# Conditioned transformer stack with neighbourhood attention, expert mixture and four attention layers

A Trainium2 kernel in raw Bass, and a series of changes to it. Each change is traced through the code, then its result is given.

The kernel keeps a 256-token activation `xT` on chip and streams weights through a ring of three slots, where SP loads a chunk into `slot(n)` once `used` shows that PE has finished with the chunk three places earlier. PE writes projections, scores and expert outputs into eight PSUM banks; ACT evaluates exponentials, logarithms and SiLU, DVE does masks, gating and residual updates, and Pool sums the modulation products of each layer into `ada_sum`. A neighbourhood-attention part and a 32-expert loop come first, then four layers, each with eight head pairs, an output projection, eleven gate-up steps and eight down steps. The loops over a layer's pairs, gate-up steps and down steps go through `steps`, which runs three steps per round and passes the round `r` to a body that builds it into its semaphore thresholds. All order between engines comes from explicit `wait_ge` counts on named semaphores.

## The inputs

The reference program's inputs, by name, type and shape:

~~~text
x: float32 [1, 256, 1024]
c: float32 [1, 1024]
ctx: float32 [1, 256, 1024]
c_ctx: float32 [1024]
w_ada: float32 [1, 1024, 6144]
b_ada: float32 [1, 6144]
norm1: float32 [1, 1024]
norm2: float32 [1, 1024]
w_in: float32 [1, 1024, 2560]
w_fourier: float32 [1, 256, 256]
w_conv: float32 [1, 3, 256]
rpb: float32 [1, 8, 15, 31]
w_out: float32 [1, 1024, 1024]
w_rg: float32 [1, 1024, 4]
b_rg: float32 [1, 4]
w_re: float32 [1, 1024, 32]
b_re: float32 [1, 32]
w_gate: float32 [1, 32, 1024, 512]
w_up: float32 [1, 32, 1024, 512]
w_down: float32 [1, 32, 512, 1024]
norm_final: float32 [1024]
c_2: float32 [1, 1024]
ada_w_2: float32 [4, 1024, 6144]
ada_b_2: float32 [4, 6144]
norm_gain_2: float32 [4, 2, 1024]
ffn_w_gate_2: float32 [4, 1024, 2816]
ffn_w_up_2: float32 [4, 1024, 2816]
ffn_w_down_2: float32 [4, 2816, 1024]
sb_w_in_2: float32 [2, 1024, 3072]
sb_w_out_2: float32 [2, 1024, 1024]
moba_w_in_2: float32 [1, 1024, 3072]
moba_qk_gain_2: float32 [1, 2, 64]
moba_w_out_2: float32 [1, 1024, 1024]
swa_w_in_2: float32 [1, 1024, 1280]
swa_qk_gain_2: float32 [1, 2, 64]
swa_sinks_2: float32 [1, 16]
swa_w_out_2: float32 [1, 1024, 1024]
~~~

## The kernel

This version passes the check below. Parts that the changes do not touch are left out, as marked.

~~~python
from contextlib import ExitStack
import numpy as np
import concourse.bass as bass
from concourse import mybir
F32 = mybir.dt.float32
ALU = mybir.AluOpType
ACT = mybir.ActivationFunctionType
AX = mybir.AxisListType
P = 128
D = 1024
KT = D // P
T = 256
TT = T // P
HD = 64
SCALE = HD ** -0.5
EPS = 1e-6
NEG = -1e30
GRID_W, NA_KW, NA_KH = 64, 16, 8
NA_HEADS = 8
NA_PAIRS = NA_HEADS // 2
PAIRS = D // (2 * HD)
G, EG = 4, 8
E = G * EG
FE = 512
FT_E = FE // P
DFF = 2816
FT = DFF // P
GU = FT // 2
MODS = 6 * KT
RING = 3
SLOT = 4096
TRI = 3 * P
LAYERS = 4
R_EXP1, R_EXP2 = 8, 25
KINDS = ("sb", "moba", "swa", "sb")
CONST = {}
# ... lines 37 to 42 left out
N_CONST = _at
VEC = {}
# ... lines 45 to 50 left out
N_VEC = _at
N_HEAD = 4
PHASES = (
    [("ada_head", N_HEAD, SLOT), ("mix", 2, SLOT), ("na", 3 * NA_PAIRS, SLOT), ("out_0", 2, SLOT), ("moe", 3 * E, SLOT)]
    + [ph for i in range(LAYERS) for ph in
       ((f"pair_{i}", PAIRS, 3 * KT * P), (f"out_{i + 1}", 2, SLOT), (f"gu_{i}", GU, SLOT), (f"down_{i}", KT, FT * P))]
)
FIRST = {}
# ... lines 59 to 62 left out
def build(nc, ins, out, subs=2 + 2 * LAYERS):
# ... lines 64 to 66 left out
    with ctx:
        def sb(name, shape):
            return ctx.enter_context(nc.sbuf_tensor(name, shape, F32))
        def sem(name):
            return ctx.enter_context(nc.semaphore(name))
# ... lines 72 to 101 left out
        bank = [ctx.enter_context(nc.psum_tensor(f"bank{i}", [P, 512], F32)) for i in range(8)]
# ... lines 103 to 112 left out
        def cst(name, lo=0, n=None):
            a, b = CONST[name]
            return const[:, a + lo:(a + lo + n) if n else b]
        def vc(name, lo=0, n=None):
            a, b = VEC[name]
            return vec[:, a + lo:(a + lo + n) if n else b]
# ... lines 119 to 122 left out
        ada_prod, ada_half, ada_quarter, ada_summed = (sem(n) for n in ("ada_prod", "ada_half", "ada_quarter", "ada_summed"))
        silu_done, mods_done, mods_step, mods_ready = (sem(n) for n in ("silu_done", "mods_done", "mods_step", "mods_ready"))
        sq_ready, ssq_done, ln_ms, rinv_ready, xn_ready, h_ready = (
            sem(n) for n in ("sq_ready", "ssq_done", "ln_ms", "rinv_ready", "xn_ready", "h_ready"))
        y_done, x_done = sem("y_done"), sem("x_done")
        bias_masked = sem("bias_masked")
        mix_proj, mix_act, mix_dve, dft_pe, dft_act = (sem(n) for n in ("mix_proj", "mix_act", "mix_dve", "dft_pe", "dft_act"))
        na = {n: sem("na_" + n) for n in (
            "qk_proj", "qk_ready", "v_ready", "scores", "s_ready", "mx", "m_ready", "e_ready", "rs", "p_ready",
            "t_done", "pt_act", "pt_dve", "o_done", "o_ready", "ada_done", "ada_ready")}
        sk = {n: sem("sb_" + n) for n in (
            "qk_proj", "qk_ready", "v_ready", "scores", "zm_ready", "abs", "exp", "ln", "sp_ready", "suffix",
            "w_ready", "a_ready", "o_done", "o_ready")}
        sf = {n: sem("sf_" + n) for n in (
            "qk_proj", "raw", "ssum", "ln", "rinv", "qn_ready", "rope", "rot", "qr_ready", "v_ready", "scores",
            "s_ready", "mx", "m_ready", "sink_in", "sink_e", "e_ready", "den", "rs", "p_ready", "t_done", "pt_act", "pt_dve",
            "o_done", "o_ready")}
        route_done, route_act, route_step, comb_done, comb_ready = (
            sem(n) for n in ("route_done", "route_act", "route_step", "comb_done", "comb_ready"))
        comb_sel, comb_bc, moe_gu, moe_silu, moe_mul, moe_hid = (
            sem(n) for n in ("comb_sel", "comb_bc", "moe_gu", "moe_silu", "moe_mul", "moe_hid"))
        zeroed = sem("zeroed")
        ffn_silu, ffn_hid = sem("ffn_silu"), sem("ffn_hid")
        stored = sem("stored")
        block = ctx.enter_context(nc.Block())
        def slot(n):
            return ring[n % RING]
        def wait_chunk(eng, n, r=0):
            eng.wait_ge(landed[n % RING], 16 * (n // RING + 1) + 16 * r)
        def wait_used(eng, n, r=0):
            eng.wait_ge(used[n % RING], n // RING + 1 + r)
        def steps(eng, lo, hi, body):
            rounds = (hi - lo) // RING
            if rounds >= 2:
                with eng.Fori(0, rounds) as r:
                    for s in range(RING):
                        body(lo + s, r)
            else:
                rounds = 0
            for step in range(lo + RING * rounds, hi):
                body(step, 0)
        def norm_bank(e):
            return bank[4 if e == 2 or e > 4 and e % 2 else 3]
        def epoch(layer):
            kind = KINDS[layer] == "sb"
            return PAIRS * sum((KINDS[i] == "sb") == kind for i in range(layer))
        @block.sync
        def _(sp):
            sp.dma_start(vec[:, :], ins["vec"]).then_inc(loaded, 16)
            sp.dma_start(const[:, :], ins["const"]).then_inc(loaded, 16)
            sp.dma_start(ctxT, ins["ctxT"]).then_inc(x_loaded, 16)
            sp.dma_start(xT[:, :, :], ins["xT"]).then_inc(x_loaded, 16)
            for name, count, width in phases:
                n0 = FIRST[name]
                def load(step, r):
                    if n0 + step >= RING:
                        wait_used(sp, n0 + step - RING, r)
                    sp.dma_start(slot(n0 + step)[:, 0:width], ins[name][step + RING * r]).then_inc(landed[(n0 + step) % RING], 16)
                if n0 < RING:
                    for step in range(count):
                        load(step, 0)
                else:
                    steps(sp, 0, count, load)
            sp.wait_ge(x_done, KT * subs)
            if subs == 2:
                sp.wait_ge(h_ready, KT * 4)
            sp.dma_start(out, xT[:, :, :]).then_inc(stored, 16)
            sp.wait_ge(stored, 16)
        @block.gpsimd
        def _(pool):
            pool.dma_start(wf[:, :, :], ins["wf"]).then_inc(side_loaded, 16)
            pool.dma_start(wr[:, :, :], ins["wr"]).then_inc(side_loaded, 16)
            pool.dma_start(bias, ins["bias"]).then_inc(side_loaded, 16)
            pool.wait_ge(side_loaded, 48)
            pool.wait_ge(loaded, 32)
            nc.gpsimd.tensor_tensor(b16, b16, cst("mask_na").unsqueeze(1).broadcast_to([P, TT * NA_HEADS, T]),
                                    ALU.add).then_inc(bias_masked, 1)
            if not layers:
                return
            pool.wait_ge(silu_done, 2)
            chunks = MODS * P // 512
            wait_used(pool, FIRST["out_0"] - RING)
            pool.wait_ge(na["p_ready"], NA_PAIRS)
            for s in range(2):
                pool.dma_start(ada_ring[s][:, :], ins["ada2"][s]).then_inc(ada_landed[s], 16)
            def chunk(c, r, s, more):
                w3 = ada_ring[s][:, :].rearrange("p (k n) -> p k n", k=KT)
                pool.wait_ge(ada_landed[s], 16 * (c // 2 + 1) + 16 * r)
                nc.gpsimd.tensor_tensor(w3, w3, c2silu[:, :].unsqueeze(2).broadcast_to([P, KT, 512]),
                                        ALU.mult).then_inc(ada_prod, 1)
                pool.wait_ge(ada_prod, c + 1 + 2 * r)
                nc.gpsimd.tensor_tensor(w3[:, 0:4, :], w3[:, 0:4, :], w3[:, 4:8, :], ALU.add).then_inc(ada_half, 1)
                pool.wait_ge(ada_half, c + 1 + 2 * r)
                nc.gpsimd.tensor_tensor(w3[:, 0:2, :], w3[:, 0:2, :], w3[:, 2:4, :], ALU.add).then_inc(ada_quarter, 1)
                pool.wait_ge(ada_quarter, c + 1 + 2 * r)
                col = 512 * (c % chunks) + 1024 * r
                nc.gpsimd.tensor_tensor(ada_sum[:, bass.ds(col, 512)], w3[:, 0, :], w3[:, 1, :],
                                        ALU.add).then_inc(ada_summed, 1)
                if more:
                    pool.wait_ge(ada_summed, c + 1 + 2 * r)
                    pool.dma_start(ada_ring[s][:, :], ins["ada2"][c + 2 + 2 * r]).then_inc(ada_landed[s], 16)
            for i in layers:
                if i > 0:
                    pool.wait_ge(mods_done, i)
                with pool.Fori(0, chunks // 2 - 1) as r:
                    for s in range(2):
                        chunk(chunks * i + s, r, s, True)
                for s in range(2):
                    chunk(chunks * (i + 1) - 2 + s, 0, s, i != layers[-1])
        @block.tensor
        def _(pe):
            mm = nc.tensor.matmul
            def norm(e):
                b = norm_bank(e)
                for k in range(KT):
                    pe.wait_ge(sq_ready, KT * e + k + 1)
                    m = mm(b[:, 0:T], cst("ones"), xsq[:, k, :], start=k == 0, stop=k == KT - 1)
                m.then_inc(ssq_done, 1)
            def project(dst, w, lo, h):
                for k in range(KT):
                    m = mm(dst, w[:, k, lo:lo + P], h[:, k, :], start=k == 0, stop=k == KT - 1)
                return m
            def rows(dst, w, lo, n, h):
                for t in range(TT):
                    for k in range(KT):
                        m = mm(dst[:, t, :], h[:, k, t * P:(t + 1) * P], w[:, k, lo:lo + n], start=k == 0, stop=k == KT - 1)
                return m
            def chunk3(n, cols):
                return slot(n)[:, 0:KT * cols].rearrange("p (k n) -> p k n", k=KT)
            def out_proj(name):
                for c in range(2):
                    n = FIRST[name] + c
                    wait_chunk(pe, n)
                    w = chunk3(n, 512)
                    for f in range(4):
                        project(bank[(4 + 4 * c + f) % 8][:, 0:T], w, f * P, mixT).then_inc(y_done if f < 3 else used[n % RING], 1)
            def values(o, h, tiles, cols):
                for i, kt in enumerate(tiles):
                    (a, b), (c, d) = cols(kt)
                    m = mm(o[64 * h:64 * h + 64, a:b], vv[:, kt, 64 * h:64 * h + 64], probT[:, h, c:d],
                           start=i == 0, stop=i == len(tiles) - 1, skip_group_check=True)
                return m
            def tri(kt):
                return ((0, T), (0, T)) if kt == 0 else ((P, T), (T, TRI))
# ... lines 267 to 269 left out
            def ada(n, dst, r=0):
                wait_chunk(pe, n, r)
                w = chunk3(n, 512)
                for f in range(4):
                    for k in range(KT):
                        m = mm(dst[:, 2 * f:2 * f + 2], w[:, k, f * P:(f + 1) * P], cc[:, k, :], start=k == 0, stop=k == KT - 1)
                return m
# ... lines 277 to 316 left out
            def na_pair(j, first, last):
# ... lines 318 to 329 left out
                    v4 = bank[1][:, :].rearrange("p (t n) -> p t n", t=4)
                    rows(v4[:, 0:2, :], w, 2 * P, P, hT)
                    rows(v4[:, 2:4, :], w, 2 * P, P, hcT).then_inc(used[n0 % RING], 1)
                if not first:
                    pe.wait_ge(na["p_ready"], j)
                    for c in range(4):
                        for kt in range(4):
                            m = nc.tensor.transpose(bank[4 + c][:, kt * P:(kt + 1) * P], prob[:, c, kt * P:(kt + 1) * P], cst("ident"))
                    m.then_inc(na["t_done"], 1)
                if not last:
                    pe.wait_ge(na["qk_ready"], j + 1)
                    ada(n0 + 1, bank[2][:, 0:8], r).then_inc(used[(n0 + 1) % RING], 1)
                    ada(n0 + 2, bank[2][:, 8:16], r).then_inc(used[(n0 + 2) % RING], 1)
                if not first:
                    pe.wait_ge(na["pt_act"], j)
                    pe.wait_ge(na["pt_dve"], j)
                    pe.wait_ge(na["v_ready"], j)
                    for h in range(2):
                        m = values(bank[3], h, range(4), lambda kt: ((0, T), (kt * T, (kt + 1) * T)))
                    m.then_inc(na["o_done"], 1)
                if not last:
                    kc = qn[:, 0:T]
                    for h in range(2):
                        hp = slice(64 * h, 64 * h + 64)
                        for q in range(TT):
                            b = bank[4 + 2 * h + q]
                            mm(b[:, 0:T], qk[hp, q * P:(q + 1) * P], qk[hp, T:2 * T], start=True, stop=True)
                            m = mm(b[:, T:2 * T], qk[hp, q * P:(q + 1) * P], kc[hp, :], start=True, stop=True)
                    m.then_inc(na["scores"], 1)
            na_pair(0, True, False)
            with pe.Fori(1, NA_PAIRS) as j:
                na_pair(j, False, False)
            na_pair(NA_PAIRS, False, True)
            pe.wait_ge(na["o_ready"], NA_PAIRS)
            out_proj("out_0")
            if subs > 1:
                norm(2)
                pe.wait_ge(h_ready, KT * 3)
                rows(bank[0][:, 0:TT * (G + E)].rearrange("p (t n) -> p t n", t=TT), wr, 0, G + E, hT).then_inc(route_done, 1)
                pe.wait_ge(comb_done, 1)
                for t in range(TT):
                    m = nc.tensor.transpose(bank[1][0:E, t * P:(t + 1) * P], comb[:, t, :], cst("ident"))
                m.then_inc(route_done, 1)
                pe.wait_ge(zeroed, 1)
                pe.wait_ge(comb_ready, 1)
                for b in range(4, 8):
                    mm(bank[b][:, :], cst("ones"), qr[:, :], start=True, stop=False, skip_group_check=True)
                n0 = FIRST["moe"]
                with pe.Fori(0, E) as e:
                    pe.wait_ge(comb_sel, e + 1)
                    mm(bank[3][:, 0:T], cst("ones")[0:E, :], comb_e[:, :], start=True, stop=True).then_inc(comb_bc, 1)
                    wait_chunk(pe, n0, e)
                    wait_chunk(pe, n0 + 1, e)
                    for f in range(FT_E):
                        if f == 3:
                            pe.wait_ge(moe_hid, 4 * e + 1)
                        m = project(bank[f % 3][:, 0:T], chunk3(n0, 512), f * P, hT)
                        if f == 3:
                            m.then_inc(used[n0 % RING], 1)
                        m = project(bank[f % 3][:, T:2 * T], chunk3(n0 + 1, 512), f * P, hT)
                        m.then_inc(moe_gu if f < 3 else used[(n0 + 1) % RING], 1)
                    wait_chunk(pe, n0 + 2, e)
                    w = slot(n0 + 2)[:, :].rearrange("p (k n) -> p k n", k=FT_E)
                    for k in range(FT_E):
                        pe.wait_ge(moe_hid, 4 * e + k + 1)
                        for d in range(KT):
                            m = mm(bank[4 + d // 2][:, (d % 2) * T:(d % 2 + 1) * T], w[:, k, d * P:(d + 1) * P], hid[:, k, :],
                                   start=False, stop=False, skip_group_check=True)
                    m.then_inc(used[(n0 + 2) % RING], 1)
                norm(3)
            for i in layers:
# ... lines 401 to 403 left out
                for m48 in range(MODS):
                    m = mm(bank[2][:, m48:m48 + 1], ada_sum[:, m48 * P:(m48 + 1) * P], cst("ones", 0, 1), start=True, stop=True)
                m.then_inc(mods_done, 1)
                norm(4 + 2 * i)
                pe.wait_ge(h_ready, KT * (5 + 2 * i))
                n0 = FIRST[f"pair_{i}"]
                base = epoch(i)
                def sb_pair(step, r, first=False, last=False):
                    j = step + RING * r + base
                    n = n0 + step
                    if not last:
                        wait_chunk(pe, n, r)
                        w = chunk3(n, 3 * P)
                        project(bank[0][:, 0:T], w, 0, hT)
                        project(bank[0][:, T:2 * T], w, P, hT).then_inc(sk["qk_proj"], 1)
                    if not first:
                        pe.wait_ge(sk["sp_ready"], j)
                        for h in range(2):
                            sp_ = soft[:, 2 + h, :]
                            mm(bank[6 + h][:, 0:T], cst("suffix"), sp_[:, 0:T], start=True, stop=False, skip_group_check=True)
                            mm(bank[6 + h][:, P:T], cst("ones"), sp_[:, T:TRI], start=False, stop=True, skip_group_check=True)
                            m = mm(bank[6 + h][:, T:TRI], cst("suffix"), sp_[:, T:TRI], start=True, stop=True, skip_group_check=True)
                        m.then_inc(sk["suffix"], 1)
                    if not last:
                        pe.wait_ge(sk["v_ready"], j)
                        rows(bank[1][:, 0:T].rearrange("p (t n) -> p t n", t=TT), w, 2 * P, P, hT).then_inc(used[n % RING], 1)
                    if not first:
                        pe.wait_ge(sk["v_ready"], j)
                        pe.wait_ge(sk["a_ready"], j)
                        for h in range(2):
                            m = values(bank[3], h, range(TT), tri)
                        m.then_inc(sk["o_done"], 1)
                    if not last:
                        pe.wait_ge(sk["qk_ready"], j + 1)
                        for h in range(2):
                            hp = slice(64 * h, 64 * h + 64)
                            mm(bank[4 + h][:, 0:T], qk[hp, T:T + P], qk[hp, 0:T], start=True, stop=True)
                            m = mm(bank[4 + h][:, T:TRI], qk[hp, T + P:2 * T], qk[hp, P:T], start=True, stop=True)
                        m.then_inc(sk["scores"], 1)
                def sf_pair(step, r, first=False, last=False):
                    j = step + RING * r + base
                    n = n0 + step
                    if not last:
                        wait_chunk(pe, n, r)
                        w = chunk3(n, 3 * P)
                        project(bank[0][:, 0:T], w, 0, hT)
                        project(bank[0][:, T:2 * T], w, P, hT).then_inc(sf["qk_proj"], 1)
                        pe.wait_ge(sf["v_ready"], j)
                        rows(bank[1][:, 0:T].rearrange("p (t n) -> p t n", t=TT), w, 2 * P, P, hT).then_inc(used[n % RING], 1)
                        pe.wait_ge(sf["raw"], 2 * j + 2)
                        mm(bank[2][:, :], cst("headones"), xsq[:, 0:2, :], start=True, stop=True).then_inc(sf["ssum"], 1)
                    if not first:
                        pe.wait_ge(sf["p_ready"], j)
                        for h in range(2):
                            for c in range(3):
                                m = nc.tensor.transpose(bank[6 + h][:, c * P:(c + 1) * P], prob[:, h, c * P:(c + 1) * P], cst("ident"))
                        m.then_inc(sf["t_done"], 1)
                    if not last:
                        pe.wait_ge(sf["qn_ready"], 2 * j + 2)
                        mm(bank[2][:, :], cst("rot"), qn[:, :], start=True, stop=True).then_inc(sf["rot"], 1)
                    if not first:
                        pe.wait_ge(sf["v_ready"], j)
                        pe.wait_ge(sf["pt_act"], j)
                        pe.wait_ge(sf["pt_dve"], j)
                        for h in range(2):
                            m = values(bank[3], h, range(TT), tri)
                        m.then_inc(sf["o_done"], 1)
                    if not last:
                        pe.wait_ge(sf["qr_ready"], j + 1)
                        for h in range(2):
                            hp = slice(64 * h, 64 * h + 64)
                            mm(bank[4 + h][:, 0:P], qr[hp, 0:P], qr[hp, T:T + P], start=True, stop=True)
                            m = mm(bank[4 + h][:, P:TRI], qr[hp, P:T], qr[hp, T:2 * T], start=True, stop=True)
                        m.then_inc(sf["scores"], 1)
                pair = sb_pair if KINDS[i] == "sb" else sf_pair
                pair(0, 0, first=True)
                steps(pe, 1, PAIRS, pair)
                pair(PAIRS, 0, last=True)
                pe.wait_ge((sk if KINDS[i] == "sb" else sf)["o_ready"], base + PAIRS)
                out_proj(f"out_{i + 1}")
                if 3 + 2 * i >= subs:
                    break
                norm(5 + 2 * i)
                pe.wait_ge(h_ready, KT * (6 + 2 * i))
                n0 = FIRST[f"gu_{i}"]
                def gate_up(step, r):
                    n = n0 + step
                    s = step % RING
                    wait_chunk(pe, n, r)
                    if step >= RING:
                        pe.wait_ge(ffn_hid, GU * i + step - (RING - 1) + RING * r)
                    w = chunk3(n, 512)
                    for half in range(2):
                        for f in range(2):
                            m = project(bank[2 * s + half][:, f * T:(f + 1) * T], w, half * 2 * P + f * P, hT)
                    m.then_inc(used[n % RING], 1)
                for step in range(RING):
                    gate_up(step, 0)
                steps(pe, RING, GU, gate_up)
                n1 = FIRST[f"down_{i}"]
                pe.wait_ge(ffn_hid, GU * (i + 1))
                def down(step, r):
                    n = n1 + step
                    wait_chunk(pe, n, r)
                    if step >= RING - 1:
                        pe.wait_ge(x_done, KT * (3 + 2 * i) + step - (RING - 1) + RING * r)
                    w = slot(n)[:, 0:FT * P].rearrange("p (k n) -> p k n", k=FT)
                    b = bank[5 + step % RING]
                    for k in range(FT):
                        m = mm(b[:, 0:T], w[:, k, :], hid[:, k, :], start=k == 0, stop=k == FT - 1)
                    m.then_inc(used[n % RING], 1)
                for step in range(2):
                    down(step, 0)
                steps(pe, 2, KT, down)
        @block.scalar
        def _(act):
            A = nc.scalar.activation
            def copy(o, i):
                return nc.scalar.copy(o, i)
            def norm(e, src, ready, out_t, g, shift):
                for k in range(KT):
                    if ready:
                        act.wait_ge(ready[0], ready[1] + (k + 1) * ready[2])
                    A(xsq[:, k, :], src[:, k, :], ACT.Square).then_inc(sq_ready, 1)
                act.wait_ge(ssq_done, e + 1)
                A(lnms, norm_bank(e)[:, 0:T], ACT.Ln, scale=1.0 / D, bias=cst("eps")).then_inc(ln_ms, 1)
                act.wait_ge(ln_ms, e + 1)
                A(rinv[:, :], lnms, ACT.Exp, scale=-0.5).then_inc(rinv_ready, 1)
                for k in range(KT):
                    act.wait_ge(xn_ready, KT * e + k + 1)
                    A(out_t[:, k, :], xn[:, k, :], ACT.Identity, scale=g(k), bias=shift(k)).then_inc(h_ready, 1)
# ... lines 535 to 538 left out
            def gcol(i):
                return lambda k: gain[:, i, k:k + 1]
            def scol(t, lo):
                return lambda k: t[:, lo + k:lo + k + 1]
# ... lines 543 to 558 left out
            def na_pair(j, first, last):
# ... lines 560 to 568 left out
                if not first:
# ... lines 570 to 574 left out
                    act.wait_ge(na["o_done"], j)
                    copy(mixT[:, 1 + j, :], bank[3][:, 0:T]).then_inc(na["o_ready"], 1)
            na_pair(0, True, False)
            with act.Fori(1, NA_PAIRS) as j:
                na_pair(j, False, False)
            na_pair(NA_PAIRS, False, True)
            if subs > 1:
                act.wait_ge(mods_ready, 2)
                norm(2, xT, (x_done, 0, 1), hT, gcol(2), scol(mod, 3 * KT))
                act.wait_ge(route_step, R_EXP1)
                A(rt[:, 4, :, 0:G], rt[:, 0, :, 0:G], ACT.Exp).then_inc(route_act, 1)
                act.wait_ge(route_step, R_EXP2)
                A(small[:, 8, :], small[:, 7, :], ACT.Exp).then_inc(route_act, 1)
                with act.Fori(0, E) as e:
                    for f in range(FT_E):
# ... lines 590 to 593 left out
                        A(gact[f % 3][:, 0, :], bank[f % 3][:, 0:T], ACT.Silu).then_inc(moe_silu, 1)
                norm(3, xT, (x_done, KT, 1), xT, lambda k: vc("normf", k, 1), lambda k: cst("zero"))
            for i in layers:
                if i == 0:
                    ready = (h_ready, KT * 3, 1)
                else:
                    ready = (x_done, KT * (1 + 2 * i), 1)
                act.wait_ge(mods_ready, 3 + i)
                norm(4 + 2 * i, xT, ready, hT, gcol(0), scol(mod, 0))
                base = epoch(i)
                def sb_pair(step, r, first=False, last=False):
                    j = step + RING * r + base
                    lne = prob[:, 0:2, 0:TRI]
                    if not first:
                        act.wait_ge(sk["zm_ready"], j)
                        A(lne, soft[:, 0:2, 0:TRI], ACT.Abs).then_inc(sk["abs"], 1)
                        act.wait_ge(sk["abs"], j)
                        A(lne, lne, ACT.Exp, scale=-1.0).then_inc(sk["exp"], 1)
                        act.wait_ge(sk["exp"], j)
                        A(lne, lne, ACT.Ln, bias=1.0).then_inc(sk["ln"], 1)
                    if not last:
                        act.wait_ge(sk["qk_proj"], j + 1)
                        copy(qk[:, :], bank[0][:, :]).then_inc(sk["qk_ready"], 1)
                    if not first:
                        act.wait_ge(sk["w_ready"], j)
                        A(probT[:, :, 0:TRI], prob[:, 2:4, 0:TRI], ACT.Exp).then_inc(sk["a_ready"], 1)
                        act.wait_ge(sk["o_done"], j)
                        copy(mixT[:, j - 1 - base, :], bank[3][:, 0:T]).then_inc(sk["o_ready"], 1)
                def sf_pair(step, r, first=False, last=False):
                    j = step + RING * r + base
# ... lines 624 to 643 left out
                    if not first:
                        act.wait_ge(sf["t_done"], j)
                        copy(probT[:, 0, 0:TRI], bank[6][:, 0:TRI]).then_inc(sf["pt_act"], 1)
                        act.wait_ge(sf["o_done"], j)
                        copy(mixT[:, j - 1 - base, :], bank[3][:, 0:T]).then_inc(sf["o_ready"], 1)
                pair = sb_pair if KINDS[i] == "sb" else sf_pair
                pair(0, 0, first=True)
                steps(act, 1, PAIRS, pair)
                pair(PAIRS, 0, last=True)
                if 3 + 2 * i >= subs:
                    break
                norm(5 + 2 * i, xT, (x_done, KT * (2 + 2 * i), 1), hT, gcol(2), scol(mod, 3 * KT))
                n0 = FIRST[f"gu_{i}"]
                def silu(step, r):
                    s = step % RING
                    wait_used(act, n0 + step, r)
                    A(gact[s][:, :, :], bank[2 * s][:, :].rearrange("p (t n) -> p t n", t=2), ACT.Silu).then_inc(ffn_silu, 1)
                for step in range(RING):
                    silu(step, 0)
                steps(act, RING, GU, silu)
        @block.vector
        def _(dve):
            V = nc.vector
            count = {}
            def then(ins, s):
                count[s] = count.get(s, 0) + 1
                ins.then_inc(CH[s], 1)
                dve.wait_ge(CH[s], count[s])
            CH = {"mods": mods_step, "route": route_step}
            def normalise(e):
                dve.wait_ge(rinv_ready, e + 1)
                for k in range(KT):
                    V.tensor_tensor(xn[:, k, :], (ctxT if e == 0 else xT)[:, k, :], rinv[:, :], ALU.mult).then_inc(xn_ready, 1)
            def update(c, f, n, a, g):
                if f < 3:
                    dve.wait_ge(y_done, 6 * a + 3 * c + f + 1)
                else:
                    wait_used(dve, n)
                d = 4 * c + f
                V.scalar_tensor_tensor(xT[:, d, :], bank[(4 + d) % 8][:, 0:T], mod[:, g * KT + d:g * KT + d + 1], xT[:, d, :],
                                       ALU.mult, ALU.add).then_inc(x_done, 1)
            for n in range(N_HEAD - RING, N_HEAD):
                wait_used(dve, n)
# ... lines 687 to 705 left out
            def row_softmax_in(k, j):
                dve.wait_ge(k["mx"], j)
                V.tensor_scalar(stat[:, 1, :], stat[:, 0, :], -1.0, None, ALU.mult).then_inc(k["m_ready"], 1)
# ... lines 709 to 748 left out
            if subs > 1:
# ... lines 750 to 752 left out
                R = lambda i, n=E: rt[:, i, :, 0:n]
                S = lambda i: small[:, i, :]
                B = lambda a, n: a.unsqueeze(2).broadcast_to([P, TT, n])
# ... lines 756 to 758 left out
                def first_max(x, mx, eq, idx, hot, n):
                    then(V.tensor_reduce(mx, x, AX.X, ALU.max), "route")
                    then(V.tensor_tensor(eq, x, B(mx, n), ALU.is_equal), "route")
                    then(V.tensor_scalar(eq, eq, -64.0, None, ALU.mult), "route")
                    then(V.tensor_tensor(eq, eq, iota(n), ALU.add), "route")
                    then(V.tensor_reduce(idx, eq, AX.X, ALU.min), "route")
                    then(V.tensor_tensor(hot, eq, B(idx, n), ALU.is_equal), "route")
# ... lines 766 to 791 left out
                with dve.Fori(0, E) as e:
                    V.tensor_scalar(comb_e[:, :], combT[:, :], const[0:E, bass.ds(CONST["ident"][0] + e, 1)], None,
                                    ALU.mult).then_inc(comb_sel, 1)
                    for f in range(FT_E):
                        dve.wait_ge(moe_silu, 4 * e + f + 1)
                        V.tensor_tensor(gact[f % 3][:, 1, :], gact[f % 3][:, 0, :], bank[f % 3][:, T:2 * T], ALU.mult).then_inc(moe_mul, 1)
                        dve.wait_ge(moe_mul, 4 * e + f + 1)
                        if f == 0:
                            dve.wait_ge(comb_bc, e + 1)
                            wait_used(dve, FIRST["moe"] + 2 - RING, e)
                        V.tensor_tensor(hid[:, f, :], gact[f % 3][:, 1, :], bank[3][:, 0:T], ALU.mult).then_inc(moe_hid, 1)
                wait_used(dve, FIRST["moe"] + 3 * E - 1)
                for d in range(KT):
                    V.scalar_tensor_tensor(xT[:, d, :], bank[4 + d // 2][:, (d % 2) * T:(d % 2 + 1) * T],
                                           mod[:, 5 * KT + d:5 * KT + d + 1], xT[:, d, :], ALU.mult, ALU.add).then_inc(x_done, 1)
                normalise(3)
            for i in layers:
                dve.wait_ge(mods_done, 1 + i)
                dve.wait_ge(x_done, KT * (2 + 2 * i))
                then(V.tensor_tensor(mod[:, :], bank[2][:, 0:MODS], vc("b_ada2", MODS * i, MODS), ALU.add), "mods")
                V.scalar_tensor_tensor(gain[:, 0, :], mod[:, KT:2 * KT], 1.0, vc("gains2", 2 * KT * i, KT), ALU.add, ALU.mult)
                V.scalar_tensor_tensor(gain[:, 2, :], mod[:, 4 * KT:5 * KT], 1.0, vc("gains2", 2 * KT * i + KT, KT),
                                       ALU.add, ALU.mult).then_inc(mods_ready, 1)
                normalise(4 + 2 * i)
                n0 = FIRST[f"pair_{i}"]
                base = epoch(i)
                def values(k, step, r, j, first):
                    if not first:
                        dve.wait_ge(k["o_done"], j)
                    wait_used(dve, n0 + step, r)
                    V.tensor_copy(vv[:, 0:2, :], bank[1][:, 0:T].rearrange("p (t n) -> p t n", t=TT)).then_inc(k["v_ready"], 1)
                def sb_pair(step, r, first=False, last=False):
                    j = step + RING * r + base
                    mask = cst("mask_sb")
                    if not first:
                        dve.wait_ge(sk["scores"], j)
                        for h in range(2):
                            m = V.scalar_tensor_tensor(soft[:, h, 0:TRI], bank[4 + h][:, 0:TRI], SCALE, mask, ALU.mult, ALU.add)
                        m.then_inc(sk["zm_ready"], 1)
                        dve.wait_ge(sk["ln"], j)
                        V.scalar_tensor_tensor(soft[:, 2:4, 0:TRI], soft[:, 0:2, 0:TRI], 0.0, prob[:, 0:2, 0:TRI],
                                               ALU.max, ALU.add).then_inc(sk["sp_ready"], 1)
                        dve.wait_ge(sk["suffix"], j)
                        for h in range(2):
                            m = V.tensor_tensor(prob[:, 2 + h, 0:TRI], soft[:, h, 0:TRI], bank[6 + h][:, 0:TRI], ALU.subtract)
                        m.then_inc(sk["w_ready"], 1)
                    if not last:
                        values(sk, step, r, j, first)
                def sf_pair(step, r, first=False, last=False):
                    j = step + RING * r + base
# ... lines 842 to 884 left out
                                        ALU.add).then_inc(sf["qr_ready"], 1)
                        values(sf, step, r, j, first)
                pair = sb_pair if KINDS[i] == "sb" else sf_pair
                pair(0, 0, first=True)
                steps(dve, 1, PAIRS, pair)
                pair(PAIRS, 0, last=True)
                for c in range(2):
                    for f in range(4):
                        update(c, f, FIRST[f"out_{i + 1}"] + c, 1 + i, 2)
                if 3 + 2 * i >= subs:
                    break
                normalise(5 + 2 * i)
                def gate_up(step, r):
                    s = step % RING
                    dve.wait_ge(ffn_silu, GU * i + step + 1 + RING * r)
                    V.tensor_tensor(hid[:, bass.ds(2 * step + 2 * RING * r, 2), :], gact[s][:, :, :],
                                    bank[2 * s + 1][:, :].rearrange("p (t n) -> p t n", t=2), ALU.mult).then_inc(ffn_hid, 1)
                for step in range(RING):
                    gate_up(step, 0)
                steps(dve, RING, GU, gate_up)
                def down(step, r):
                    wait_used(dve, FIRST[f"down_{i}"] + step, r)
                    d = step + RING * r
                    x = xT[:, bass.ds(d, 1), :]
                    V.scalar_tensor_tensor(x, bank[5 + step % RING][:, 0:T].unsqueeze(1), mod[:, bass.ds(5 * KT + d, 1)], x,
                                           ALU.mult, ALU.add).then_inc(x_done, 1)
                for step in range(2):
                    down(step, 0)
                steps(dve, 2, KT, down)
def constants():
    i, t = np.arange(P), np.arange(T)
    col = {}
    col["ident"] = np.eye(P)
    col["ones"] = np.ones((P, P))
    col["headones"] = i[:, None] // HD == i[None, :] // HD
    half, d = HD // 2, i % HD
    rot = np.zeros((P, P))
# ... lines 922 to 955 left out
def cols(v):
    v = np.asarray(v)
    return np.ascontiguousarray(np.moveaxis(v.reshape(*v.shape[:-1], -1, P), -1, 0)).reshape(P, -1)
def by_row(w, lo, n):
    return w[:, lo:lo + n].reshape(-1, P, n).transpose(1, 0, 2)
def lay_out(a):
# ... lines 962 to 965 left out
    o["vec"] = np.concatenate([
# ... lines 967 to 970 left out
        np.tile(f["moba_qk_gain_2"][0].T, (2, 1)), np.tile(f["swa_qk_gain_2"][0].T, (2, 1)),
# ... lines 972 to 1000 left out
    for i, kind in enumerate(KINDS):
# ... lines 1002 to 1012 left out
        g_, u_, d_ = f["ffn_w_gate_2"][i], f["ffn_w_up_2"][i], f["ffn_w_down_2"][i]
        o[f"gu_{i}"] = np.stack([np.concatenate([by_row(g_, 256 * n, 256), by_row(u_, 256 * n, 256)], 2) for n in range(GU)])
        o[f"down_{i}"] = np.stack([by_row(d_, P * n, P) for n in range(KT)])
    shape = {name: (n, P, width) for name, n, width in PHASES}
    shape["ada2"] = (LAYERS * 12, P, SLOT)
    return {k: np.ascontiguousarray(v.reshape(shape.get(k, v.shape))) for k, v in o.items()}
def kernel(**inputs):
    import concourse.bacc as bacc
    from concourse.bass_utils import run_bass_kernel_spmd
    nc = bacc.Bacc("TRN2", target_bir_lowering=False, num_devices=1)
    arrays = {f"in_{k}": v for k, v in lay_out(inputs).items()}
    ins = {k: nc.dram_tensor("in_" + k, arrays["in_" + k].shape, F32, kind="ExternalInput").ap() for k in
           [n[3:] for n in arrays]}
    out = nc.dram_tensor("out_xT", (P, KT, T), F32, kind="ExternalOutput").ap()
    build(nc, ins, out)
    r = run_bass_kernel_spmd(nc, [arrays], core_ids=[0])
    y = np.asarray(r.results[0]["out_xT"])
    return np.ascontiguousarray(y.transpose(2, 1, 0)).reshape(1, T, D)
~~~

## The check

Each version is built for the chip and then run in the instruction-level simulator with its race detector on. The run must end, and the outputs must be finite and agree with the reference within bounds. A version can fail by a data race (a PSUM bank conflict among them), a semaphore race, a deadlock, NaN or inf, wrong values, a read of memory that it has not written, or a refusal by the build. The simulator fills memory that was never written with NaN and refuses most reads of bytes that still belong to an earlier tile.

## Change 1, to the kernel above

~~~diff
--- before.py
+++ after.py
@@ -344,6 +344,7 @@
                     pe.wait_ge(na["pt_act"], j)
                     pe.wait_ge(na["pt_dve"], j)
                     pe.wait_ge(na["v_ready"], j)
+                    pe.wait_ge(na["o_ready"], j - 1)
                     for h in range(2):
                         m = values(bank[3], h, range(4), lambda kt: ((0, T), (kt * T, (kt + 1) * T)))
                     m.then_inc(na["o_done"], 1)
@@ -377,6 +378,7 @@
                 n0 = FIRST["moe"]
                 with pe.Fori(0, E) as e:
                     pe.wait_ge(comb_sel, e + 1)
+                    pe.wait_ge(moe_hid, 4 * e)
                     mm(bank[3][:, 0:T], cst("ones")[0:E, :], comb_e[:, :], start=True, stop=True).then_inc(comb_bc, 1)
                     wait_chunk(pe, n0, e)
                     wait_chunk(pe, n0 + 1, e)
@@ -465,6 +467,7 @@
                         pe.wait_ge(sf["v_ready"], j)
                         pe.wait_ge(sf["pt_act"], j)
                         pe.wait_ge(sf["pt_dve"], j)
+                        pe.wait_ge(sf["o_ready"], j - 1)
                         for h in range(2):
                             m = values(bank[3], h, range(TT), tri)
                         m.then_inc(sf["o_done"], 1)
@@ -490,16 +493,16 @@
                     n = n0 + step
                     s = step % RING
                     wait_chunk(pe, n, r)
-                    if step >= RING:
+                    if step >= RING - 1:
                         pe.wait_ge(ffn_hid, GU * i + step - (RING - 1) + RING * r)
                     w = chunk3(n, 512)
                     for half in range(2):
                         for f in range(2):
                             m = project(bank[2 * s + half][:, f * T:(f + 1) * T], w, half * 2 * P + f * P, hT)
                     m.then_inc(used[n % RING], 1)
-                for step in range(RING):
+                for step in range(2):
                     gate_up(step, 0)
-                steps(pe, RING, GU, gate_up)
+                steps(pe, 2, GU, gate_up)
                 n1 = FIRST[f"down_{i}"]
                 pe.wait_ge(ffn_hid, GU * (i + 1))
                 def down(step, r):
@@ -658,9 +661,9 @@
                     s = step % RING
                     wait_used(act, n0 + step, r)
                     A(gact[s][:, :, :], bank[2 * s][:, :].rearrange("p (t n) -> p t n", t=2), ACT.Silu).then_inc(ffn_silu, 1)
-                for step in range(RING):
+                for step in range(2):
                     silu(step, 0)
-                steps(act, RING, GU, silu)
+                steps(act, 2, GU, silu)
         @block.vector
         def _(dve):
             V = nc.vector
@@ -899,9 +902,9 @@
                     dve.wait_ge(ffn_silu, GU * i + step + 1 + RING * r)
                     V.tensor_tensor(hid[:, bass.ds(2 * step + 2 * RING * r, 2), :], gact[s][:, :, :],
                                     bank[2 * s + 1][:, :].rearrange("p (t n) -> p t n", t=2), ALU.mult).then_inc(ffn_hid, 1)
-                for step in range(RING):
+                for step in range(2):
                     gate_up(step, 0)
-                steps(dve, RING, GU, gate_up)
+                steps(dve, 2, GU, gate_up)
                 def down(step, r):
                     wait_used(dve, FIRST[f"down_{i}"] + step, r)
                     d = step + RING * r
~~~

The change adds PE waits before the writes to `bank[3]` in `na_pair`, the expert loop and `sf_pair`, and peels two `gate_up` and `silu` steps instead of `RING` on PE, ACT and DVE. Two things are to be checked: whether the `ffn_hid` threshold frees `bank[2 * s]` and `bank[2 * s + 1]` at every looped step, and whether each added `o_ready` or `moe_hid` count is reachable when awaited.

`steps(pe, 2, GU, gate_up)` has (11 - 2) // 3 = 3 rounds and no remainder, so PE runs steps 2, 3 and 4 with `r` from 0 to 2. With g = step + 3r, the awaited `ffn_hid` count is `GU * i` + g - 2. Step g - 3 used the same two banks; its DVE multiply is increment g - 2 and itself awaited ACT's `ffn_silu`, so both reads are over. At g = 2 the count is `GU * i`, met by earlier layers, and `h_ready` covers older readers. ACT and DVE cover the same eleven steps with the same g.

`na["o_ready"]` j - 1 comes from ACT's copy for the previous pair, which awaits `na["o_done"]` j - 1, signalled in PE's previous pair. `moe_hid` at `4 * e` is the count PE awaited with k = 3 in expert e - 1. In `sf_pair`, PE has passed `sf["pt_act"]` at j, which ACT issues after its copy for `o_ready` j - 1. With `base` 0 and 8, the second such layer begins at 8, the first layer's total. Every added wait ends.

Verdict: it passes the check.

Result: the version passed the check.

## Change 2, on top of change 1

~~~diff
--- before.py
+++ after.py
@@ -432,6 +432,7 @@
                     if not first:
                         pe.wait_ge(sk["v_ready"], j)
                         pe.wait_ge(sk["a_ready"], j)
+                        pe.wait_ge(sk["o_ready"], j - 1)
                         for h in range(2):
                             m = values(bank[3], h, range(TT), tri)
                         m.then_inc(sk["o_done"], 1)
@@ -467,7 +468,6 @@
                         pe.wait_ge(sf["v_ready"], j)
                         pe.wait_ge(sf["pt_act"], j)
                         pe.wait_ge(sf["pt_dve"], j)
-                        pe.wait_ge(sf["o_ready"], j - 1)
                         for h in range(2):
                             m = values(bank[3], h, range(TT), tri)
                         m.then_inc(sf["o_done"], 1)
~~~

The change moves PE's `o_ready` wait before `values` from `sf_pair` to `sb_pair`, on the `sk` semaphore. Two things are to be checked: whether ACT's copy of `bank[3]` into `mixT` is ordered before the next `values` in `sf_pair` by `sf["pt_act"]` and the other waits, and whether `sk["o_ready"]` reaches `j - 1` without needing the `o_done` that follows the wait.

In `sf_pair`, ACT ends pair j - 1 with `copy(mixT[:, j - 1 - base, :], bank[3][:, 0:T])`. Its pair j then issues `copy(probT[:, 0, 0:TRI], bank[6][:, 0:TRI]).then_inc(sf["pt_act"], 1)`, one increment per pair. PE awaits `sf["pt_act"]` at j before `values` writes `bank[3]`. The Trainium skill's page "TensorE: Matmul & The Clock Gate" states that ACT is strict FIFO, so count j follows the earlier read of `bank[3]`. At a layer's end PE awaits `["o_ready"]` at `base + PAIRS`, so no copy is open when the second such layer starts. The bank is free at every pair.

In `sb_pair`, the awaited j - 1 is made by ACT's copy in pair j - 1, which needs `sk["o_done"]` j - 1, signalled by PE one pair earlier. PE has also passed `sk["a_ready"]` at j, which ACT issues after that copy. The `o_done` that follows the new wait is number j, which no instruction needed for `o_ready` j - 1 awaits. With `base` 0 in layer 0 and 8 in layer 3, the first awaited counts are 0 and 8, both already due. The wait always ends.

Verdict: it passes the check.

Result: the version passed the check.

## Change 3, on top of change 1

~~~diff
--- before.py
+++ after.py
@@ -432,6 +432,7 @@
                     if not first:
                         pe.wait_ge(sk["v_ready"], j)
                         pe.wait_ge(sk["a_ready"], j)
+                        pe.wait_ge(sk["o_ready"], j - 1)
                         for h in range(2):
                             m = values(bank[3], h, range(TT), tri)
                         m.then_inc(sk["o_done"], 1)
@@ -661,9 +662,9 @@
                     s = step % RING
                     wait_used(act, n0 + step, r)
                     A(gact[s][:, :, :], bank[2 * s][:, :].rearrange("p (t n) -> p t n", t=2), ACT.Silu).then_inc(ffn_silu, 1)
-                for step in range(2):
+                for step in range(RING):
                     silu(step, 0)
-                steps(act, 2, GU, silu)
+                steps(act, RING, GU, silu)
         @block.vector
         def _(dve):
             V = nc.vector
~~~

The change adds a PE wait on `sk["o_ready"]` before `values` in `sb_pair`, and peels `RING` steps of ACT's `silu` while PE and DVE peel two. Two things are to be checked: whether `silu` awaits the right `used` count and finds `gact[s]` free at every step, and whether `sk["o_ready"]` reaches `j - 1` at each pair, including the first of a later layer.

`steps(act, RING, GU, silu)` has (11 - 3) // 3 = 2 rounds over steps 3, 4 and 5, then steps 9 and 10. Together with the three peeled steps this is g = 0 to 10, once each and in order. `wait_used(act, n0 + step, r)` asks for (n0 + step) // 3 + 1 + r, the count of chunk n0 + g, and `step % RING` equals g % 3, so bank and `gact[s]` match PE's step g. `gact[s]` was last read by DVE's multiply of step g - 3. PE's step g, for g from 3 upward, awaited `ffn_hid` at `GU * i` + g - 2, which includes that multiply, before it signalled `used`. For g below 3, the readers of the previous layer ended before PE's `pe.wait_ge(ffn_hid, GU * (i + 1))` there, and for layer 0 the expert loop's readers ended before PE's last `moe_hid` wait.

In `sb_pair`, PE has passed `sk["a_ready"]` at j. ACT issues that activation after its copy for `sk["o_ready"]` j - 1, whose `sk["o_done"]` j - 1 PE signalled one pair earlier. Layer 3 has `base` 8, so its first wait asks for 8, which layer 0's eight pairs supplied. Both places hold.

Verdict: it passes the check.

Result: the version passed the check.

## Change 4, on top of change 1

~~~diff
--- before.py
+++ after.py
@@ -432,6 +432,7 @@
                     if not first:
                         pe.wait_ge(sk["v_ready"], j)
                         pe.wait_ge(sk["a_ready"], j)
+                        pe.wait_ge(sk["o_ready"], j - 1)
                         for h in range(2):
                             m = values(bank[3], h, range(TT), tri)
                         m.then_inc(sk["o_done"], 1)
~~~

The change adds a PE wait on `sk["o_ready"]` for `j - 1` before `values` writes `bank[3]` in `sb_pair`. Two things are to be checked: whether ACT can reach that count without the `sk["o_done"]` that PE signals after the wait, and whether `base` keeps `j - 1` in step with the `sk["o_ready"]` count across both "sb" layers.

ACT's pair j ends with `act.wait_ge(sk["o_done"], j)` and the copy that raises `sk["o_ready"]` to j. PE's new wait in pair j asks for j - 1, which belongs to ACT's pair j - 1 and needs `sk["o_done"]` j - 1. PE signalled that in its own pair j - 1. The `o_done` behind the new wait is number j, which no instruction needed for j - 1 awaits. Directly before, PE also passed `pe.wait_ge(sk["a_ready"], j)`, and ACT issues that activation after the copy of pair j - 1. No circle can form.

`epoch` counts eight pairs for each earlier layer of the same kind. The "sb" layers are 0 and 3, so `base` is 0 and 8. In each, pair 0 is `first` and skips the wait, then `steps` gives 1 to 7 and the last call gives 8. The awaited counts are 0 to 7 in layer 0 and 8 to 15 in layer 3. Layer 0 makes eight increments, and PE awaited all of them at `base + PAIRS` before `out_proj`. The count stays in step with `j`.

Verdict: it passes the check.

Result: the version passed the check.

## Change 5, on top of change 4

~~~diff
--- before.py
+++ after.py
@@ -378,7 +378,6 @@
                 n0 = FIRST["moe"]
                 with pe.Fori(0, E) as e:
                     pe.wait_ge(comb_sel, e + 1)
-                    pe.wait_ge(moe_hid, 4 * e)
                     mm(bank[3][:, 0:T], cst("ones")[0:E, :], comb_e[:, :], start=True, stop=True).then_inc(comb_bc, 1)
                     wait_chunk(pe, n0, e)
                     wait_chunk(pe, n0 + 1, e)
~~~

The change removes PE's `moe_hid` wait for `4 * e` before the expert loop's matmul of `comb_e` into `bank[3]`. Two things are to be checked: whether DVE's last read of `bank[3]` for the previous expert is ordered before that matmul by the remaining waits, and whether ACT's and DVE's reads of `bank[0]` to `bank[2]` are ordered before the next expert's `project` calls.

DVE reads `bank[3]` four times per expert, in the multiply into `hid[:, f, :]`, and each read raises `moe_hid` once. In expert e - 1, PE awaits `moe_hid` at 4 * (e - 1) + k + 1 before each group of output matmuls. At k = 3 this is 4e, so all four reads are complete before PE leaves that expert. The matmul of `comb_e` for expert e comes later in PE's stream. At e = 0 the removed count is 0 and orders nothing. `bank[3]` is free at every trip.

Each `moe_hid` increment follows DVE's wait for `moe_mul` at its own number, and that multiply followed `moe_silu` at the same number. A count of 4e therefore means that ACT's reads of columns 0 to `T` and DVE's reads of columns `T` to `2 * T` in `bank[f % 3]` are over for f = 0 to 3. The next expert's first three `project` pairs take banks 0, 1 and 2 after that. Its f = 3 returns to `bank[0]` and has its own wait at `4 * e + 1`, the end of f = 0. All three banks are ordered.

Verdict: it passes the check.

Result: the version passed the check.
